# A change to a kernel

A Trainium2 kernel in raw Bass. Each change is traced through the code before it is run; then its result is given, and at the end why.

## The inputs

From the reference program:

~~~python
D_MODEL = 1024
BATCH = 1
SEQ = 1024
DEPTH = 1
DEC_BATCH = 8
DEC_SEQ = 1
PAST_LEN = 2048
PAGE_SIZE = 128
MLA_HEADS = 8
QK_NOPE = 64
QK_ROPE = 32
QK_HEAD = QK_NOPE + QK_ROPE
V_HEAD = 64
Q_LORA = 256
KV_LORA = 256
ROPE_THETA = 10000.0
Q_BLOCK = 128
MLA_SCALE = QK_HEAD ** -0.5
C_CONV = 512
CONV_W = 31
MEM_TOKENS = 256
MEM_HEADS = 4
MEM_HD = 128
MEM_W = MEM_HEADS * MEM_HD
MEM_SCALE = MEM_HD ** -0.5
N_BRANCH = 3
IN_COLS = Q_LORA + KV_LORA + QK_ROPE + 2 * C_CONV + MEM_W + N_BRANCH * D_MODEL
N_EXPERTS = 64
TOP_K = 8
D_EXPERT = 256
D_SHARED = 256
ROUTED_SCALE = 2.5
MOE_BLOCK = 128
EPS = 1e-6
kernel_name = 'mla_conformer_memory_moe_decode_step'
~~~

The reference program's inputs, by name, type and shape:

~~~text
x_prompt: float32 [1, 1024, 1024]
x_sample: float32 [8, 1, 1024]
mem_prompt: float32 [1, 256, 1024]
cache_latent: float32 [1, 160, 128, 256]
cache_krope: float32 [1, 160, 128, 32]
state_conv: float32 [1, 8, 30, 512]
cache_mem_k: float32 [1, 8, 256, 4, 128]
cache_mem_v: float32 [1, 8, 256, 4, 128]
page_table: int32 [8, 16]
g_attn_norm: float32 [1, 1024]
w_in: float32 [1, 1024, 5152]
g_q_lora: float32 [1, 256]
w_uq: float32 [1, 256, 768]
g_q_mla: float32 [1, 96]
g_kv_lora: float32 [1, 256]
w_uk: float32 [1, 256, 8, 64]
w_uv: float32 [1, 256, 8, 64]
g_k_mla: float32 [1, 96]
w_o_mla: float32 [1, 512, 1024]
w_dw: float32 [1, 31, 512]
b_dw: float32 [1, 512]
g_conv_ln: float32 [1, 512]
b_conv_ln: float32 [1, 512]
w_conv_out: float32 [1, 512, 1024]
g_mem_norm: float32 [1, 1024]
w_mem_kv: float32 [1, 1024, 1024]
g_q_mem: float32 [1, 128]
g_k_mem: float32 [1, 128]
w_o_mem: float32 [1, 512, 1024]
w_out: float32 [1, 1024, 1024]
g_ffn_norm: float32 [1, 1024]
w_router: float32 [1, 1024, 64]
b_router: float32 [1, 64]
w_e_gate: float32 [1, 64, 1024, 256]
w_e_up: float32 [1, 64, 1024, 256]
w_e_down: float32 [1, 64, 256, 1024]
w_s_gate: float32 [1, 1024, 256]
w_s_up: float32 [1, 1024, 256]
w_s_down: float32 [1, 256, 1024]
~~~

## The kernel

This version passes the check below. Parts that the changes do not touch are left out, as marked.

~~~python
from contextlib import ExitStack
import numpy as np
import concourse.bass as bass
from concourse import mybir
F32 = mybir.dt.float32
BF16 = mybir.dt.bfloat16
I32 = mybir.dt.int32
ALU = mybir.AluOpType
ACT = mybir.ActivationFunctionType
AX = mybir.AxisListType
P = 128
D = 1024
KD = D // P
SEQ = 1024
NT = SEQ // P
DB = 8
TOK = SEQ + DB
# ... lines 18 to 22 left out
KC = CC // P
CW = 31
HIST = CW - 1
# ... lines 26 to 30 left out
NPAGE = PAST // PAGE
NPHYS = DB * NPAGE + (DB * NPAGE + 3) // 4
NE, TOPK, DE = 64, 8, 256
# ... lines 34 to 39 left out
SC_MEM = MHD ** -0.5
def spread(ap, n, at=1):
    v = ap.unsqueeze(at)
    shape = list(v.shape)
    shape[at] = n
    return v.broadcast_to(shape)
class Core:
    def __init__(self, nc):
        self.nc = nc
        self.stack = ExitStack()
# ... lines 50 to 58 left out
    def sb(self, name, shape, dt=F32):
        return self.stack.enter_context(self.nc.sbuf_tensor(name, shape, dt))
    def ps(self, name, cols=512, dt=F32):
        return self.stack.enter_context(self.nc.psum_tensor(name, [P, cols], dt))
    def sem(self, name):
        self.sems.append(self.nc.alloc_semaphore(name))
        return self.sems[-1]
    def start_at_one(self, engine, sems, names):
        for name in names.split():
            engine.sem_inc(sems[name], 1)
# ... lines 69 to 73 left out
        cleared = c.sem("buffers_cleared")
# ... lines 75 to 99 left out
        pT = c.ps("mem_pT", 1024)
        pK = c.ps("mem_pK")
        pV = c.ps("mem_pV")
        x_in, w_in, g_in, next_in = c.sem("mem_x_in"), c.sem("mem_w_in"), c.sem("mem_g_in"), c.sem("mem_next_in")
        squares, mean, rsq = c.sem("mem_squares"), c.sem("mem_mean"), c.sem("mem_rsq")
        h_ready, hT_psum, hT_ready, kv_psum = c.sem("mem_h_ready"), c.sem("mem_hT_psum"), c.sem("mem_hT_ready"), c.sem("mem_kv_psum")
# ... lines 106 to 190 left out
class Steps:
    def __init__(self, sem, t, per):
        self.sem, self.base, self.per, self.n = sem, t * per, per, 0
    def mark(self, instruction):
        instruction.then_inc(self.sem, 1)
        self.n += 1
    def wait(self, engine):
        engine.wait_ge(self.sem, self.base + self.n)
    def end(self):
        assert self.n == self.per, (self.n, self.per)
# ... lines 201 to 228 left out
        mask = c.sb("mask", [P, SEQ])
# ... lines 230 to 246 left out
        pT = c.ps("pT", 1024)
# ... lines 248 to 260 left out
        S = {n: c.sem("t_" + n) for n in names}
        LOOPS = range(0, NT - 2, 2)
        VS = 16
# ... lines 264 to 382 left out
                    v.tensor_scalar(h[:, :], x[:, :], r1[:, 0:1], None, ALU.mult).then_inc(S["h_ready"], 1)
# ... lines 384 to 452 left out
                        v.sem_inc(S["passed"], 1)
# ... lines 454 to 581 left out
def stage_conv(nc, a, o, keep):
    GROUPS = ((0, 512), (512, 512), (SEQ, DB))
# ... lines 584 to 598 left out
        last = c.sb("last_rows", [HIST, CC])
# ... lines 600 to 602 left out
        pU, pG, pM = c.ps("pU", 1024), c.ps("pG", 1024), c.ps("pM", 1024)
        pX, pT = c.ps("pX"), c.ps("pTc")
        w_in = [c.sem(f"c_w_in{i}") for i in range(KC)]
        S = {n: c.sem("c_" + n) for n in """small_in state_in cleared u_psum sig_ready glu_ready taps_psum taps_ready
            state_psum state_ready tap conv_s mean_psum mean_ready centred squares var_psum sqrt_ready recip normed
            conv_ready last_psum last_ready stored state_moved""".split()}
# ... lines 609 to 722 left out
def stage_sample(nc, a, o, keep):
    LC = LORA + 1
    NG = NPAGE // 4
    JH = NPAGE * NHEAD
    MJ = MT // P
    with Core(nc) as c:
# ... lines 729 to 732 left out
        table = c.sb("pages", [1, DB * NPAGE], I32)
# ... lines 734 to 758 left out
        half = c.sb("half", [P, JH])
        rk = c.sb("rk", [P, NPAGE, NHEAD])
# ... lines 761 to 776 left out
        pT = c.ps("pTs", 1024)
        pK = [c.ps("pKs0"), c.ps("pKs1")]
        pS, pX, pC, pR = c.ps("pSs"), c.ps("pXs"), c.ps("pCs"), c.ps("pRs")
        S = {n: c.sem("s_" + n) for n in """w_in table_in set_v set_a set_p set_d cleared kr_sq rot_v rot_ready krT_psum krT_ready
            cT_psum cT_ready kn_psum sq_ready ss_ready s_psum n_ready r_ready s_ready sT_psum m1_ready m1T_psum m2_ready
            mb_psum centred p_ready ctx_psum den ctx_ready ctxT_psum ctxT_ready mkT_psum mkT_ready ms_psum
            ms_ready used mo_ready end_psum end_v new_in passed passed_p""".split()}
# ... lines 784 to 786 left out
        with c.block() as block:
# ... lines 788 to 840 left out
                def take(b, g):
                    act.wait_ge(S["cT_psum"], NG * b + g + 1)
                    if g >= 2:
                        act.wait_ge(S["kn_psum"], NPAGE * b + 4 * (g - 1))
                    else:
                        act.wait_ge(S["s_psum"], 1 + b)
                    act.activation(cT[g % 2][:, :, :, :], pT[:, :].rearrange("p (n k q) -> p n k q", n=4, k=KL), ACT.Copy).then_inc(S["cT_ready"], 1)
# ... lines 848 to 968 left out
            def _(pe):
                I = keep.ident
                pe.wait_ge(S["w_in"], 48)
                for half_ in range(2):
                    pe.wait_ge(S["set_a"], half_)
                    for h in range(4):
                        for k in range(KL):
                            at = (h * KL + k) * P
# ... lines 977 to 983 left out
                for i in range(4):
                    for h in range(NHEAD):
                        at = (i * NHEAD + h) * DB
# ... lines 987 to 991 left out
                for k in range(KL):
                    for h in range(NHEAD):
                        at = (k * NHEAD + h) * DB
# ... lines 995 to 997 left out
                def turn(p, g):
                    for i in range(4):
                        for k in range(KL):
                            mm = pe.transpose(pT[:, (i * KL + k) * P:(i * KL + k + 1) * P], lat[p][:, 4 * g + i, k * P:(k + 1) * P], I[:, :])
                    mm.then_inc(S["cT_psum"], 1)
# ... lines 1003 to 1067 left out
                    pe.sem_inc(S["passed"], 1)
# ... lines 1069 to 1086 left out
def stage_merge(nc, a, keep):
    GROUPS = tuple((i * (TOK // 3), TOK // 3) for i in range(3))
    NU = 3 * len(GROUPS)
    with Core(nc) as c:
        wg = [c.sb(f"w_gate{p}", [P, 3, KD, P]) for p in range(2)]
# ... lines 1092 to 1095 left out
        pG = [c.ps(f"pGate{i}") for i in range(3)]
        pY = [c.ps(f"pBranch{i}") for i in range(3)]
        S = {n: c.sem("m_" + n) for n in "o_in o_sample unit_psum sig_ready unit_used gated".split()}
        w_in = [c.sem(f"m_w_in{p}") for p in range(2)]
        w_used = c.sem("m_w_used")
        with c.block() as block:
# ... lines 1102 to 1132 left out
            def _(v):
                v.sem_inc(S["unit_used"], 3)
                with v.Fori(0, KD // 2) as j:
                    for p in range(2):
                        cc = 2 * j + p
                        for u in range(NU):
                            at, n = GROUPS[u // 3]
                            merged = keep.mergedT[:, cc, at:at + n]
                            done = 2 * 3 * cc + 2 * (u // 3)
# ... lines 1142 to 1150 left out
            def _(pe):
                branch = (lambda at, n, k: oT[:, 0, k, at:at + n], lambda at, n, k: keep.convT[:, k, at:at + n], lambda at, n, k: oT[:, 1, k, at:at + n])
                with pe.Fori(0, KD // 2) as j:
                    for p in range(2):
                        pe.wait_ge(w_in[p], 96 * j + 96)
                        for u in range(NU):
                            at, n = GROUPS[u // 3]
# ... lines 1158 to 1167 left out
                        pe.wait_ge(S["unit_psum"], NU * (2 * j + p) + NU)
                        pe.sem_inc(w_used, 1)
# ... lines 1170 to 1176 stand in the diff
        w_out = c.sb("w_out", [P, KD, D])
        w_r = c.sb("w_router", [P, KD, NE])
        w_sgu = c.sb("w_sgu", [P, KD, 2 * DE])
# ... lines 1180 to 1182 left out
        before = c.sb("before", [P, P])
        ones = c.sb("ones_f", [P, P])
        valid = c.sb("valid", [P, 2])
# ... lines 1186 to 1200 left out
        mask = c.sb("chosen", [P, NE])
        wsum = c.sb("wsum", [P, 1])
        wr = c.sb("wrecip", [P, 1])
        wt = c.sb("weights", [P, NE])
        cum = c.sb("cum", [P, NE])
        rk = c.sb("rank_raw", [P, NE])
        sg = c.sb("sh_sig", [P, DE])
# ... lines 1208 to 1214 stand in the diff
        pX, pT, pD = c.ps("pXf", 1024), c.ps("pTf", 1024), c.ps("pDf", 1024)
        pR, pGU = c.ps("pRf"), c.ps("pGUf")
# ... lines 1217 to 1229 stand in the diff
                                 a["w_out"][0].rearrange("(k p) n -> p k n", p=P)[:, :, half * 512:(half + 1) * 512]).then_inc(w_out_in[half], 16)
                sp.dma_start(w_r[:, :, :], a["w_router"][0].rearrange("(k p) n -> p k n", p=P)).then_inc(S["w_in"], 16)
                sp.dma_start(w_sgu[:, :, 0:DE], a["w_s_gate"][0].rearrange("(k p) n -> p k n", p=P)).then_inc(S["w_in"], 16)
                sp.dma_start(w_sgu[:, :, DE:2 * DE], a["w_s_up"][0].rearrange("(k p) n -> p k n", p=P)).then_inc(S["w_in"], 16)
                sp.dma_start(w_sd[:, :, :], a["w_s_down"][0].rearrange("(k p) n -> p k n", p=P)).then_inc(S["w_in"], 16)
# ... lines 1235 to 1253 left out
                sp.wait_ge(S["h2_stored"], 1 + 16 * NTT)
                sp.wait_ge(S["acc_stored"], 1 + 16 * NTT)
                sp.wait_ge(S["trash_in"], 16 * 2 * (TRASH // 64))
            @block.gpsimd
            def _(pool):
# ... lines 1259 to 1270 stand in the diff
                        act.wait_ge(S["x_cleared"], 1)
                    act.activation(mT[:, :, 0:width], keep.mergedT[:, :, cols], ACT.Copy).then_inc(S["mT_ready"], 1)
# ... lines 1273 to 1291 left out
                with act.Fori(0, NT // 2 - 1) as j:
                    for p in range(2):
                        t = 2 * j + p
                        tile(t, p, bass.ds((t + 1) * P, P), P)
                tile(NT - 2, 0, slice(SEQ - P, SEQ), P)
                tile(NT - 1, 1, slice(SEQ, TOK), DB)
# ... lines 1298 to 1306 stand in the diff
                    if not first:
                        v.wait_ge(S["acc_ready"], t)
                    v.tensor_tensor(x2s[p][:, :], pX[:, :], x[:, :], ALU.add).then_inc(S["x2_ready"], 1)
                    v.wait_ge(S["squares"], t + 1)
                    v.tensor_scalar(n1[:, :], ss[:, :], 1.0 / D, EPS, ALU.mult, ALU.add).then_inc(S["mean"], 1)
# ... lines 1312 to 1314 left out
                def tile(t, p, sample=0, last=False):
                    own = Steps(S["steps"], t, VS)
# ... lines 1317 to 1319 left out
                    v.sem_inc(S["passed"], 1)
                    own.mark(v.max(out=m8[:, :], in_=bi[:, :]))
                    own.wait(v)
                    v.sem_inc(S["passed"], 1)
# ... lines 1324 to 1330 left out
                    own.wait(v)
                    own.mark(v.tensor_reduce(wsum[:, :], wt[:, :], AX.X, ALU.add))
                    own.wait(v)
                    own.mark(v.tensor_scalar(wsum[:, :], wsum[:, :], 1e-30 if sample else 0.0, None, ALU.add))
# ... lines 1335 to 1368 stand in the diff
                        tile(2 * j + p, p)
                tile(NT - 2, 0)
                v.wait_ge(S["x2_psum"], 1 + NT)
                v.wait_ge(S["x2_ready"], 1 + NT)
                v.memset(mT[:, :, :], 0.0)
# ... lines 1374 to 1386 stand in the diff
                def project(t):
                    pe.wait_ge(S["mT_ready"], t + 1)
# ... lines 1389 to 1394 left out
                def tile(t, last=False):
                    pe.wait_ge(S["h2_ready"], t + 1)
                    pe.wait_ge(S["shT_ready"], 1 + t)
                    for k in range(KD):
# ... lines 1399 to 1408 stand in the diff
                    pe.wait_ge(S["sh_ready"], 1 + 2 * t)
# ... lines 1410 to 1426 left out
                    mm.then_inc(S["down_psum"], 1)
                project(0)
                with pe.Fori(0, NT) as t:
# ... lines 1430 to 1461 stand in the diff
            return eng.value_load(keep.passes[0:1, 0:1], min_val=1, max_val=-(-TOK // CAP))
        def over_experts(eng, start, body, end=None):
            n = passes_of(eng)
            with eng.Fori(0, n) as q:
                if start:
                    start(q)
                with eng.Fori(0, NE // W - 1) as j:
                    for r in range(W):
                        body(q, j, r, False)
                for r in range(W):
                    body(q, NE // W - 1, r, True)
# ... lines 1473 to 1657 stand in the diff
    keep = Keep()
# ... lines 1659 to 1664 stand in the diff
        keep.mergedT = top.sb("mergedT", [P, KD, TOK])
        with Core(nc) as mid:
# ... lines 1667 to 1688 left out
            keep.oT_s = mid.sb("oT_s", [P, 4, DB])
# ... lines 1690 to 1697 stand in the diff
def constants():
    positions = np.arange((NPAGE + 1) * P)
    positions[PAST:] = PAST
    rates = (10000.0 ** (-np.arange(ROPE // 2, dtype=np.float32) / (ROPE // 2))).astype(np.float32)
# ... lines 1702 to 1708 stand in the diff
        sin=np.concatenate([sin, sin], 1),
# ... lines 1710 to 1719 stand in the diff
        "w_dw", "b_dw", "g_conv_ln", "b_conv_ln", "w_conv_out", "g_mem_norm", "w_mem_kv", "g_q_mem", "g_k_mem", "w_o_mem",
        "w_out", "g_ffn_norm", "w_router", "b_router", "w_e_gate", "w_e_up", "w_e_down", "w_s_gate", "w_s_up", "w_s_down"]
# ... lines 1722 to 1745 left out
~~~

## The check

Each version is built for the chip and then run in the instruction-level simulator with its race detector on. The run must end, and the outputs must be finite and agree with the reference within bounds. A version can fail by a data race, a semaphore race, a deadlock, NaN or inf, wrong values, a read of memory that it has not written, or a refusal by the build. The simulator fills memory that was never written with NaN and refuses most reads of bytes that still belong to an earlier tile.

## Change 1, to the kernel above

~~~diff
--- before.py
+++ after.py
@@ -1170,7 +1170,10 @@
 CAP = 192
 TRASH = CAP
 ROWS = TOK + TRASH
-BIG = 1.0e6
+GR = 32
+NG_E = CAP // GR
+GT = -(-(-(-TOK // GR)) // NG_E) * NG_E
+ROUND = 12582912.0
 def stage_mixer(nc, a, keep):
     NTT = NT + 1
     with Core(nc) as c:
@@ -1208,7 +1211,17 @@
         sgg = c.sb("sh_gate", [P, DE])
         sh = c.sb("sh_h", [P, DE])
         shT = c.sb("sh_hT", [P, 2, P])
-        cst = c.sb("val_consts", [P, NTT, 3])
+        tokid = c.sb("token_ids", [P, NTT])
+        ebase = c.sb("expert_base", [P, NE])
+        kth = c.sb("kth", [P, TOPK])
+        pre = [c.sb(f"prefix{i}", [P, GR + NE]) for i in range(2)]
+        posm = c.sb("chosen_place", [P, NE])
+        sel = c.sb("place_hot", [P, TOPK, NE])
+        picked = c.sb("picked", [P, TOPK, NE])
+        dest = c.sb("record_place", [P, NE])
+        dest8 = c.sb("record_place8", [P, TOPK])
+        dest_i = [c.sb(f"record_row{p}", [P, TOPK], I32) for p in range(2)]
+        rec = [c.sb(f"record{p}", [P, TOPK, 2]) for p in range(2)]
         thr = c.sb("thresholds", [1, 6])
         over = c.sb("over", [1, 6])
         cmax = c.sb("cmax", [1, 2])
@@ -1217,13 +1230,17 @@
         w_out_in = [c.sem(f"f_w_out_in{half}") for half in range(2)]
         S = {n: c.sem("f_" + n) for n in """w_in small_in set_p trash_in x_in x_cleared mT_ready x2_psum x2_ready squares
             mean rsq h2_ready h2_stored hT_psum hT_ready route_psum sc_ready steps mask_ready rank_psum tab_ready
-            sig_ready sh_ready shT_psum shT_ready down_psum acc_ready acc_stored count passed""".split()}
-        VS = 13
+            sig_ready sh_ready shT_psum shT_ready down_psum acc_ready acc_stored count passed
+            table_filled rec_ready rec_stored rec_done places""".split()}
+        VS = 8
+        VP = 15
         with c.block() as block:
             @block.sync
             def _(sp):
+                sp.dma_start(keep.table, a["k_table"]).then_inc(S["table_filled"], 16)
                 for dst, src in ((g_f[:, :], a["g_ffn_norm"][0].partition_broadcast(P)), (b_r[:, :], a["b_router"][0].partition_broadcast(P)),
-                                 (before[:, :], a["k_before"]), (valid[:, :], a["k_valid"]), (cst[:, :, :], a["k_vals"]), (thr[:, :], a["k_thresholds"])):
+                                 (before[:, :], a["k_before"]), (valid[:, :], a["k_valid"]), (thr[:, :], a["k_thresholds"]),
+                                 (tokid[:, :], a["k_tokid"]), (ebase[:, :], a["k_ebase"]), (kth[:, :], a["k_kth"])):
                     sp.dma_start(dst, src).then_inc(S["small_in"], 16)
                 for half in range(2):
                     sp.dma_start(w_out[:, :, half * 512:(half + 1) * 512],
@@ -1259,12 +1276,28 @@
                 pool.memset(ones[:, :], 1.0).then_inc(S["set_p"], 1)
                 pool.memset(zero[:, :], 0.0).then_inc(S["set_p"], 1)
                 pool.memset(cum[:, :], 0.0).then_inc(S["set_p"], 1)
-                with pool.Fori(0, NTT) as t:
+                def norm(t):
                     pool.wait_ge(S["mean"], t + 1)
                     pool.tensor_tensor(r1[:, :], n1[:, :], keep.mhalf[:, 0:1], ALU.pow).then_inc(S["rsq"], 1)
+                def record(t, p, rows):
+                    pool.wait_ge(S["rec_ready"], t + 1)
+                    pool.sem_inc(S["passed"], 1)
+                    for k in range(TOPK):
+                        pool.indirect_dma_start(out=keep.table, out_offset=bass.IndirectOffsetOnAxis(ap=dest_i[p][0:rows, k:k + 1], axis=0),
+                                                in_=rec[p][0:rows, k, :], in_offset=None).then_inc(S["rec_stored"], 16)
+                    pool.wait_ge(S["rec_stored"], 128 * t + 128)
+                    pool.sem_inc(S["rec_done"], 1)
+                norm(0)
+                pool.wait_ge(S["table_filled"], 16)
+                with pool.Fori(0, NT // 2) as j:
+                    for p in range(2):
+                        norm(2 * j + p + 1)
+                        record(2 * j + p, p, P)
+                record(NT, 0, DB)
             @block.scalar
             def _(act):
                 c.start_at_one(act, S, "x2_ready x2_psum tab_ready h2_stored acc_stored shT_ready count sh_ready acc_ready")
+                act.sem_inc(S["rec_done"], 2)
                 def take_merged(t, cols, width):
                     act.wait_ge(S["x2_psum"], 1 + t)
                     if width < P:
@@ -1298,9 +1331,10 @@
                 tile(NT, 0, None, 0)
             @block.vector
             def _(v):
-                v.wait_ge(S["small_in"], 96)
+                v.wait_ge(S["small_in"], 128)
                 v.wait_ge(S["set_p"], 3)
-                v.tensor_copy(keep.vals[:, :, 0:3, :], spread(cst[:, :, :], NE, 3))
+                for buf in pre:
+                    v.memset(buf[:, 0:GR], 0.0)
                 def head(t, p, first=False):
                     v.wait_ge(S["x_in"], 16 * t + 16)
                     v.wait_ge(S["x2_psum"], 1 + t + 1)
@@ -1335,34 +1369,50 @@
                     own.wait(v)
                     own.mark(v.reciprocal(wr[:, :], wsum[:, :]))
                     own.wait(v)
-                    own.mark(v.tensor_scalar(wt[:, :], wt[:, :], wr[:, 0:1], 2.5, ALU.mult, ALU.mult))
-                    own.wait(v)
-                    for i in range(3, 6):
-                        part = keep.vals[:, t, i, :]
-                        if i < 5:
-                            own.mark(v.tensor_copy(part, wt[:, :]))
-                            own.wait(v)
-                            own.mark(v.tensor_tensor(wt[:, :], wt[:, :], part, ALU.subtract))
-                            own.wait(v)
-                        else:
-                            v.tensor_copy(part, wt[:, :]).then_inc(S["tab_ready"], 1)
+                    v.tensor_scalar(wt[:, :], wt[:, :], wr[:, 0:1], 2.5, ALU.mult, ALU.mult).then_inc(S["tab_ready"], 1)
                     v.wait_ge(S["sig_ready"], t + 1)
                     v.tensor_tensor(sgg[:, :], sg[:, :], pGU[:, 0:DE], ALU.mult).then_inc(S["sh_ready"], 1)
                     v.wait_ge(S["sh_ready"], 1 + 2 * t + 1)
                     v.tensor_tensor(sh[:, :], sgg[:, :], pGU[:, DE:2 * DE], ALU.mult).then_inc(S["sh_ready"], 1)
                     if not last:
                         head(t + 1, 1 - p)
+                    own.end()
+                    place = Steps(S["places"], t, VP)
+                    place.mark(v.tensor_copy(pre[0][:, GR:], mask[:, :]))
+                    for i in range(6):
+                        place.wait(v)
+                        place.mark(v.tensor_tensor(pre[(i + 1) % 2][:, GR:], pre[i % 2][:, GR:], pre[i % 2][:, GR - 2 ** i:GR + NE - 2 ** i], ALU.add))
+                    place.wait(v)
+                    place.mark(v.tensor_tensor(posm[:, :], pre[0][:, GR:], mask[:, :], ALU.mult))
+                    place.wait(v)
+                    v.tensor_tensor(sel[:, :, :], spread(posm[:, :], TOPK), spread(kth[:, :], NE, 2), ALU.is_equal)
                     v.wait_ge(S["rank_psum"], t + 1)
                     v.tensor_tensor(rk[:, :], pR[:, 128:128 + NE], cum[:, :], ALU.add).then_inc(S["count"], 1)
-                    v.wait_ge(S["count"], 1 + 3 * t + 1)
-                    v.tensor_tensor(cum[:, :], pR[:, 256:256 + NE], cum[:, :], ALU.add)
-                    v.scalar_tensor_tensor(rk[:, :], rk[:, :], BIG, mask[:, :], ALU.add, ALU.mult).then_inc(S["count"], 1)
-                    v.wait_ge(S["count"], 1 + 3 * t + 2)
-                    v.tensor_scalar(keep.rank[:, t, :], rk[:, :], -BIG, None, ALU.add).then_inc(S["count"], 1)
+                    v.wait_ge(S["count"], 1 + 2 * t + 1)
+                    v.tensor_tensor(cum[:, :], pR[:, 256:256 + NE], cum[:, :], ALU.add).then_inc(S["count"], 1)
+                    place.mark(v.tensor_scalar(dest[:, :], rk[:, :], 0.5 - GR / 2, 1.0 / GR, ALU.add, ALU.mult))
+                    place.wait(v)
+                    place.mark(v.tensor_scalar(dest[:, :], dest[:, :], ROUND, None, ALU.add))
+                    place.wait(v)
+                    v.scalar_tensor_tensor(rk[:, :], rk[:, :], float(NE * GT), ebase[:, :], ALU.mult, ALU.add)
+                    place.mark(v.tensor_scalar(dest[:, :], dest[:, :], -ROUND, 1.0 - GR * NE * GT, ALU.add, ALU.mult))
+                    place.wait(v)
+                    place.mark(v.tensor_tensor(dest[:, :], dest[:, :], rk[:, :], ALU.add))
+                    place.wait(v)
+                    place.mark(v.tensor_tensor(picked[:, :, :], sel[:, :, :], spread(dest[:, :], TOPK), ALU.mult))
+                    place.wait(v)
+                    place.mark(v.tensor_reduce(dest8[:, :], picked[:, :, :], AX.X, ALU.add))
+                    place.wait(v)
+                    v.wait_ge(S["rec_done"], t + 1)
+                    v.tensor_copy(dest_i[p][:, :], dest8[:, :])
+                    v.tensor_copy(rec[p][:, :, 0], tokid[:, t:t + 1].broadcast_to([P, TOPK]) if isinstance(t, int) else tokid[:, bass.ds(t, 1)].broadcast_to([P, TOPK]))
+                    place.mark(v.tensor_tensor(picked[:, :, :], sel[:, :, :], spread(wt[:, :], TOPK), ALU.mult))
+                    place.wait(v)
+                    v.tensor_reduce(rec[p][:, :, 1], picked[:, :, :], AX.X, ALU.add).then_inc(S["rec_ready"], 1)
+                    place.end()
                     v.wait_ge(S["down_psum"], t + 1)
                     v.wait_ge(S["acc_stored"], 1 + 16 * t)
                     v.tensor_tensor(acc[:, :], pD[:, :], x2s[p][:, :], ALU.add).then_inc(S["acc_ready"], 1)
-                    own.end()
                 head(0, 0, first=True)
                 with v.Fori(0, NT // 2 - 1) as j:
                     for p in range(2):
@@ -1374,13 +1424,13 @@
                 v.memset(x[:, :], 0.0).then_inc(S["x_cleared"], 1)
                 tile(NT - 1, 1)
                 tile(NT, 0, sample=1, last=True)
-                v.wait_ge(S["count"], 1 + 3 * NTT)
+                v.wait_ge(S["count"], 1 + 2 * NTT)
                 v.tensor_reduce(cmax[:, 0:1], cum[0:1, :], AX.X, ALU.max).then_inc(S["count"], 1)
-                v.wait_ge(S["count"], 1 + 3 * NTT + 1)
+                v.wait_ge(S["count"], 1 + 2 * NTT + 1)
                 v.tensor_scalar(over[:, :], thr[:, :], cmax[:, 0:1], None, ALU.is_lt).then_inc(S["count"], 1)
-                v.wait_ge(S["count"], 1 + 3 * NTT + 2)
+                v.wait_ge(S["count"], 1 + 2 * NTT + 2)
                 v.tensor_reduce(cmax[:, 1:2], over[:, :], AX.X, ALU.add).then_inc(S["count"], 1)
-                v.wait_ge(S["count"], 1 + 3 * NTT + 3)
+                v.wait_ge(S["count"], 1 + 2 * NTT + 3)
                 v.tensor_copy(keep.passes[:, :], cmax[:, 1:2]).then_inc(S["count"], 1)
             @block.tensor
             def _(pe):
@@ -1399,10 +1449,10 @@
                         mm = pe.transpose(pT[:, k * P:(k + 1) * P], h2[:, k * P:(k + 1) * P], keep.ident[:, :])
                     mm.then_inc(S["hT_psum"], 1)
                     pe.wait_ge(S["w_in"], 64)
-                    pe.wait_ge(S["small_in"], 96)
+                    pe.wait_ge(S["small_in"], 128)
                     pe.wait_ge(S["set_p"], 3)
                     pe.wait_ge(S["hT_ready"], t + 1)
-                    pe.wait_ge(S["count"], 1 + 3 * t)
+                    pe.wait_ge(S["count"], 1 + 2 * t)
                     for k in range(KD):
                         mm = pe.matmul(pR[:, 0:NE], hT[:, k, :], w_r[:, k, :], start=k == 0, stop=k == KD - 1)
                     mm.then_inc(S["route_psum"], 1)
@@ -1430,32 +1480,35 @@
                     tile(t)
                 tile(NT, last=True)
 def stage_experts(nc, a, o, keep):
-    NTT = NT + 1
     CB = CAP - P
+    CQ = D // 4
     W = 4
-    Y0 = 8
+    Y0 = 3 * W
     with Core(nc) as c:
-        wgu = [c.sb(f"we_gu{p}", [P, KD, 2 * DE]) for p in range(2)]
-        wd = [c.sb(f"we_d{p}", [P, 2, D]) for p in range(2)]
-        xg = [c.sb(f"xg{p}", [P, 2, D]) for p in range(2)]
+        wg = [c.sb(f"we_g{p}", [P, KD, DE]) for p in range(W)]
+        wu = [c.sb(f"we_u{p}", [P, KD, DE]) for p in range(W)]
+        wd = [c.sb(f"we_d{p}", [P, 2, D]) for p in range(W)]
+        xg = [c.sb(f"xg{p}", [P, NG_E, CQ]) for p in range(2)]
         xT = [c.sb(f"xT{p}", [P, KD, CAP]) for p in range(2)]
         yb = [c.sb(f"yb{p}", [P, 2, D]) for p in range(2)]
-        slots = c.sb("slots", [P, CAP])
-        trash = c.sb("trash", [P, 2])
-        hot = c.sb("hot", [P, NTT, CAP], BF16)
-        row = c.sb("row", [P, 2, 6])
-        idxf = c.sb("idxf", [P, 2])
-        idx = [c.sb(f"idx{i}", [P, 2], I32) for i in range(W)]
-        wc = [c.sb(f"wc{i}", [P, 2]) for i in range(W)]
-        sg = c.sb("sg", [P, 2, CAP])
-        gs = c.sb("gs", [P, 2, CAP])
-        h = c.sb("h_e", [P, 2, CAP])
-        pT = [c.ps(f"pTe{i}") for i in range(2)]
+        tab = c.sb("slot_table", [GR, NE, NG_E, 2])
+        rows4 = c.sb("quarter_rows", [P, NE, NG_E], I32)
+        rows1 = c.sb("slot_rows", [P, NE, 2], I32)
+        share = c.sb("slot_weights", [P, NE, 2])
+        primer = c.sb("primer", [P, 2, TOPK])
+        gi = [c.sb(f"gather_rows{r}", [P, NG_E], I32) for r in range(W)]
+        si = [c.sb(f"add_rows{r}", [P, 2], I32) for r in range(W)]
+        wc = [c.sb(f"wc{r}", [P, 2]) for r in range(W)]
+        sg = [c.sb(f"silu{p}", [P, 2, CAP]) for p in range(2)]
+        h = [c.sb(f"h_e{p}", [P, 2, CAP]) for p in range(2)]
+        pG = [c.ps(f"pGe{p}") for p in range(2)]
+        pU = [c.ps(f"pUe{p}") for p in range(2)]
         pY = [c.ps(f"pYe{i}") for i in range(2)]
-        pG, pU, pI = c.ps("pGe"), c.ps("pUe"), c.ps("pIe")
-        S = {n: c.sem("e_" + n) for n in """const_in cleared hot_ready tbl_psum steps idx_ready xT_psum xT_ready gu_psum
-            sig_ready gate_ready h_ready y_psum y_vec y_act passed copied slots_moved rows_added""".split()}
-        w_in = [c.sem(f"e_w_in{p}") for p in range(2)]
+        pZ = c.ps("pZe")
+        S = {n: c.sem("e_" + n) for n in """table_in rows_ready gi_ready si_ready g_psum u_psum silu_ready h_ready xT_ready y_psum y_act y_vec
+            rows_added passed copied""".split()}
+        gu_in = [c.sem(f"e_gu_in{p}") for p in range(W)]
+        d_in = [c.sem(f"e_d_in{p}") for p in range(W)]
         x_in = [c.sem(f"e_x_in{p}") for p in range(2)]
         added = [c.sem(f"e_added{g}") for g in range(2)]
         def passes_of(eng):
@@ -1473,185 +1526,175 @@
                 if end:
                     end(q)
             return n
+        n_of = (P, CB)
+        quarter = keep.h_dram.rearrange("t (a n) -> (t a) n", a=4)
         with c.block() as block:
             @block.sync
             def _(sp):
-                sp.dma_start(slots[:, :], a["k_slots"]).then_inc(S["const_in"], 16)
-                sp.dma_start(trash[:, :], a["k_trash"]).then_inc(S["const_in"], 16)
+                def table(q):
+                    sp.wait_ge(S["y_psum"], Y0 + 3 * NE * q)
+                    sp.dma_start(tab[:, :, :, :], keep.table.rearrange("(i e g) v -> i e g v", i=GR, e=NE)[:, :, bass.ds(NG_E * q, NG_E), :]).then_inc(S["table_in"], 16)
                 def load(q, j, r, last):
                     e = W * j + r
-                    p = r % 2
-                    sp.wait_ge(S["y_psum"], 4 * (NE * q + e) + 4)
-                    row_ = e if last else bass.ds(e, 1)
-                    for dst, name in ((wgu[p][:, :, 0:DE], "w_e_gate"), (wgu[p][:, :, DE:2 * DE], "w_e_up"), (wd[p][:, :, :], "w_e_down")):
-                        src = a[name][0][e:e + 1] if last else a[name][0][row_]
-                        sp.dma_start(dst, src.rearrange("o (k p) n -> p (o k) n", p=P)).then_inc(w_in[p], 16)
+                    sp.wait_ge(S["y_psum"], 3 * (NE * q + e) + 3)
+                    for dst, name, sem in ((wg[r][:, :, :], "w_e_gate", gu_in[r]), (wu[r][:, :, :], "w_e_up", gu_in[r]), (wd[r][:, :, :], "w_e_down", d_in[r])):
+                        src = a[name][0][e:e + 1] if last else a[name][0][bass.ds(e, 1)]
+                        layout = "o (k p) n -> p (o k) n" if name == "w_e_down" else "o (p k) n -> p (o k) n"
+                        sp.dma_start(dst, src.rearrange(layout, p=P)).then_inc(sem, 16)
                     if r == W - 1:
                         sp.sem_inc(S["passed"], 1)
-                n = over_experts(sp, None, load)
+                n = over_experts(sp, table, load)
                 for g in range(2):
-                    sp.wait_ge(added[g], n * (16 * NE))
+                    sp.wait_ge(added[g], n * (16 * NE) + 16)
                 for i in range(4):
                     sp.dma_start(o["y_prompt"][i * 256:(i + 1) * 256, :], keep.acc_dram[i * 256:(i + 1) * 256, :]).then_inc(S["copied"], 16)
                 sp.dma_start(o["y_sample"], keep.acc_dram[SEQ:TOK, :]).then_inc(S["copied"], 16)
                 sp.wait_ge(S["copied"], 80)
             @block.gpsimd
             def _(pool):
-                n_of = (P, CB)
-                def gather(q, j, r):
-                    u = NE * q + W * j + r
-                    pool.wait_ge(S["idx_ready"], 1 + u + 1)
-                    pool.wait_ge(S["xT_psum"], 1 + 4 * u)
+                for g in range(2):
+                    pool.dma_start(primer[:, g, :], a["k_kth"]).then_inc(added[g], 16)
+                def gather(q, j, r, ahead):
+                    u = NE * q + W * j + r + ahead
+                    s = (r + ahead) % W
+                    pool.wait_ge(S["gi_ready"], u + 1)
+                    pool.wait_ge(S["xT_ready"], 1 + u)
                     pool.sem_inc(S["passed"], 1)
-                    for g in range(2):
-                        pool.indirect_dma_start(out=xg[r % 2][0:n_of[g], g, :], out_offset=None, in_=keep.h_dram[:, :],
-                                                in_offset=bass.IndirectOffsetOnAxis(ap=idx[r % W][0:n_of[g], g:g + 1], axis=0)).then_inc(x_in[r % 2], 16)
+                    for g in range(NG_E):
+                        pool.indirect_dma_start(out=xg[s % 2][:, g, :], out_offset=None, in_=quarter,
+                                                in_offset=bass.IndirectOffsetOnAxis(ap=gi[s][:, g:g + 1], axis=0)).then_inc(x_in[s % 2], 16)
                 def start(q):
-                    gather(q, 0, 0)
-                    gather(q, 0, 1)
+                    for ahead in range(3):
+                        gather(q, 0, 0, ahead)
                 def body(q, j, r, last):
                     u = NE * q + W * j + r
-                    if not (last and r >= W - 2):
-                        gather(q, j, r + 2)
-                    for g in range(2):
-                        pool.wait_ge(S["y_vec"], 1 + 2 * u + g + 1)
-                        pool.wait_ge(S["y_act"], 1 + 2 * u + g + 1)
-                        pool.sem_inc(S["passed"], 1)
-                        pool.indirect_dma_start(out=keep.acc_dram[:, :], out_offset=bass.IndirectOffsetOnAxis(ap=idx[r][0:n_of[g], g:g + 1], axis=0),
-                                                in_=yb[r % 2][0:n_of[g], g, :], in_offset=None, compute_op=ALU.add).then_inc(added[g], 16)
+                    if not (last and r >= W - 3):
+                        gather(q, j, r, 3)
                     for g in range(2):
                         pool.wait_ge(added[g], 16 * u + 16)
                     pool.sem_inc(S["rows_added"], 1)
+                    for g in range(2):
+                        if g == 0:
+                            pool.wait_ge(S["y_act"], 3 + 3 * u + 2)
+                        else:
+                            pool.wait_ge(S["y_act"], 3 + 3 * u + 3)
+                            pool.wait_ge(S["y_vec"], 1 + u + 1)
+                        pool.sem_inc(S["passed"], 1)
+                        pool.indirect_dma_start(out=keep.acc_dram[:, :], out_offset=bass.IndirectOffsetOnAxis(ap=si[r][0:n_of[g], g:g + 1], axis=0),
+                                                in_=yb[r % 2][0:n_of[g], g, :], in_offset=None, compute_op=ALU.add).then_inc(added[g], 16)
                 over_experts(pool, start, body)
             @block.scalar
             def _(act):
                 act.sem_inc(S["rows_added"], 1)
-                act.sem_inc(S["xT_psum"], 4)
-                c.start_at_one(act, S, "xT_psum rows_added tbl_psum idx_ready xT_ready h_ready y_vec y_act")
-                def take(q, j, r):
+                act.sem_inc(S["h_ready"], 2)
+                act.sem_inc(S["y_act"], 3)
+                act.sem_inc(S["y_vec"], 1)
+                act.sem_inc(S["xT_ready"], 2)
+                def silu(q, j, r):
                     u = NE * q + W * j + r
-                    for s in range(4):
-                        act.wait_ge(S["xT_psum"], 5 + 4 * u + s + 1)
-                        act.activation(xT[r % 2][:, 2 * s:2 * s + 2, :], pT[s % 2][:, 0:2 * CAP].rearrange("p (k n) -> p k n", k=2), ACT.Copy).then_inc(S["xT_ready"], 1)
+                    act.wait_ge(S["g_psum"], u + 1)
+                    act.wait_ge(S["h_ready"], u + 1)
+                    act.activation(sg[r % 2][:, :, :], pG[r % 2][:, 0:2 * CAP].rearrange("p (f n) -> p f n", f=2), ACT.Silu).then_inc(S["silu_ready"], 1)
                 def body(q, j, r, last):
                     u = NE * q + W * j + r
-                    act.wait_ge(S["gu_psum"], u + 1)
-                    act.activation(sg[:, :, :], pG[:, 0:2 * CAP].rearrange("p (f n) -> p f n", f=2), ACT.Sigmoid).then_inc(S["sig_ready"], 1)
                     if not (last and r == W - 1):
-                        take(q, j, r + 1)
+                        silu(q, j + (r + 1) // W, (r + 1) % W)
                     act.wait_ge(S["rows_added"], 1 + u)
-                    for g in range(2):
-                        n = (P, CB)[g]
-                        act.wait_ge(S["y_psum"], Y0 + 4 * u + 2 * g + 2)
-                        act.activation(yb[r % 2][0:n, g, 512:D], pY[1][0:n, :], ACT.Copy, scale=wc[r][0:n, g:g + 1]).then_inc(S["y_act"], 1)
-                over_experts(act, lambda q: take(q, 0, 0), body)
+                    act.wait_ge(S["si_ready"], u + 1)
+                    for half in range(2):
+                        act.wait_ge(S["y_psum"], Y0 + 3 * u + half + 1)
+                        act.activation(yb[r % 2][:, 0, half * 512:(half + 1) * 512], pY[half][:, :], ACT.Copy, scale=wc[r][:, 0:1]).then_inc(S["y_act"], 1)
+                    act.wait_ge(S["y_psum"], Y0 + 3 * u + 3)
+                    act.activation(yb[r % 2][0:CB, 1, 512:D], pZ[CB:2 * CB, :], ACT.Copy, scale=wc[r][CB:2 * CB, 1:2]).then_inc(S["y_act"], 1)
+                over_experts(act, lambda q: silu(q, 0, 0), body)
             @block.vector
             def _(v):
-                v.memset(pI[:, :], 0.0).then_inc(S["cleared"], 1)
-                v.wait_ge(S["const_in"], 32)
-                def table(q, j, r, last=False):
-                    e = W * j + r
-                    u = NE * q + e
-                    v.wait_ge(S["tbl_psum"], 1 + u)
-                    rank = keep.rank[:, :, e:e + 1] if isinstance(e, int) else keep.rank[:, :, bass.ds(e, 1)]
-                    v.tensor_tensor(hot[:, :, :], spread(slots[:, :], NTT), rank.broadcast_to([P, NTT, CAP]), ALU.is_equal).then_inc(S["hot_ready"], 1)
-                def rows(q, j, r):
+                def rows(q):
+                    v.wait_ge(S["table_in"], 16 * q + 16)
+                    v.wait_ge(S["y_act"], 3 + 3 * NE * q)
+                    for i in range(4):
+                        at = slice(GR * i, GR * i + GR)
+                        v.tensor_scalar(rows4[at, :, :], tab[:, :, :, 0], 4.0, float(i), ALU.mult, ALU.add)
+                        v.tensor_copy(rows1[at, :, 0], tab[:, :, i, 0])
+                        v.tensor_copy(share[at, :, 0], tab[:, :, i, 1])
+                        v.tensor_copy(rows1[at, :, 1], tab[:, :, 4 + i % 2, 0])
+                        e = v.tensor_copy(share[at, :, 1], tab[:, :, 4 + i % 2, 1])
+                    e.then_inc(S["rows_ready"], 1)
+                    v.wait_ge(S["rows_ready"], q + 1)
+                def of(e):
+                    return slice(e, e + 1) if isinstance(e, int) else bass.ds(e, 1)
+                def gather_ring(q, j, r, ahead):
+                    v.tensor_copy(gi[(r + ahead) % W][:, :], rows4[:, of(W * j + r + ahead), :].rearrange("p o g -> p (o g)")).then_inc(S["gi_ready"], 1)
+                def add_ring(q, j, r, ahead):
+                    s = (r + ahead) % W
+                    v.tensor_copy(si[s][:, :], rows1[:, of(W * j + r + ahead), :].rearrange("p o g -> p (o g)"))
+                    v.tensor_copy(wc[s][:, :], share[:, of(W * j + r + ahead), :].rearrange("p o g -> p (o g)")).then_inc(S["si_ready"], 1)
+                def turn(q, j, r, uses):
                     u = NE * q + W * j + r
-                    own = Steps(S["steps"], u, 4)
-                    v.wait_ge(S["tbl_psum"], 1 + u + 1)
-                    own.mark(v.tensor_copy(row[:, :, :], pI[:, 0:12].rearrange("p (g n) -> p g n", g=2)))
-                    own.wait(v)
-                    own.mark(v.scalar_tensor_tensor(row[:, :, 2], row[:, :, 2], -1.0, trash[:, :], ALU.add, ALU.mult))
-                    own.wait(v)
-                    v.tensor_reduce(wc[r % W][:, :], row[:, :, 3:6], AX.X, ALU.add)
-                    own.mark(v.tensor_reduce(idxf[:, :], row[:, :, 0:3], AX.X, ALU.add))
-                    own.wait(v)
-                    own.mark(v.tensor_copy(idx[r % W][:, :], idxf[:, :]))
-                    own.wait(v)
-                    own.end()
-                    v.sem_inc(S["idx_ready"], 1)
+                    p = r % 2
+                    v.wait_ge(x_in[p], 16 * NG_E * uses + 16 * NG_E)
+                    v.transpose(xT[p][:, :, :].rearrange("p c (g i) -> p g c i", g=NG_E), xg[p][:, :, :].rearrange("p g (j c) -> p g c j", c=KD)).then_inc(S["xT_ready"], 1)
+                def gate(q, j, r):
+                    u = NE * q + W * j + r
+                    v.wait_ge(S["silu_ready"], u + 1)
+                    v.wait_ge(S["u_psum"], u + 1)
+                    v.tensor_tensor(h[r % 2][:, :, :], sg[r % 2][:, :, :], pU[r % 2][:, 0:2 * CAP].rearrange("p (f n) -> p f n", f=2), ALU.mult).then_inc(S["h_ready"], 1)
                 def start(q):
-                    table(q, 0, 0)
-                    rows(q, 0, 0)
-                    table(q, 0, 1)
-                    rows(q, 0, 1)
+                    rows(q)
+                    for ahead in range(3):
+                        gather_ring(q, 0, 0, ahead)
+                    add_ring(q, 0, 0, 0)
+                    turn(q, 0, 0, NE // 2 * q)
+                    turn(q, 0, 1, NE // 2 * q)
+                    gate(q, 0, 0)
                 def body(q, j, r, last):
                     u = NE * q + W * j + r
-                    ahead = not (last and r >= W - 2)
-                    if ahead:
-                        table(q, j, r + 2)
-                    v.wait_ge(S["sig_ready"], u + 1)
-                    v.tensor_tensor(gs[:, :, :], sg[:, :, :], pG[:, 0:2 * CAP].rearrange("p (f n) -> p f n", f=2), ALU.mult).then_inc(S["gate_ready"], 1)
-                    v.wait_ge(S["gate_ready"], u + 1)
-                    v.tensor_tensor(h[:, :, :], gs[:, :, :], pU[:, 0:2 * CAP].rearrange("p (f n) -> p f n", f=2), ALU.mult).then_inc(S["h_ready"], 1)
+                    if not (last and r >= W - 3):
+                        gather_ring(q, j, r, 3)
+                    if not (last and r == W - 1):
+                        add_ring(q, j, r, 1)
+                    if not (last and r >= W - 2):
+                        turn(q, j + (r + 2) // W, (r + 2) % W, NE // 2 * q + W // 2 * j + (r + 2) // 2)
+                    if not (last and r == W - 1):
+                        gate(q, j + (r + 1) // W, (r + 1) % W)
                     v.wait_ge(S["rows_added"], 1 + u)
-                    if ahead:
-                        rows(q, j, r + 2)
-                    for g in range(2):
-                        n = (P, CB)[g]
-                        v.wait_ge(S["y_psum"], Y0 + 4 * u + 2 * g + 1)
-                        v.tensor_scalar(yb[r % 2][0:n, g, 0:512], pY[0][0:n, :], wc[r][0:n, g:g + 1], None, ALU.mult).then_inc(S["y_vec"], 1)
-                def end(q):
-                    v.wait_ge(S["tbl_psum"], 1 + NE * q + NE)
-                    v.tensor_scalar(slots[:, :], slots[:, :], float(CAP), None, ALU.add).then_inc(S["slots_moved"], 1)
-                    v.wait_ge(S["slots_moved"], q + 1)
-                over_experts(v, start, body, end)
+                    v.wait_ge(S["si_ready"], u + 1)
+                    v.wait_ge(S["y_psum"], Y0 + 3 * u + 3)
+                    v.tensor_scalar(yb[r % 2][0:CB, 1, 0:512], pZ[0:CB, :], wc[r][0:CB, 1:2], None, ALU.mult).then_inc(S["y_vec"], 1)
+                over_experts(v, start, body)
             @block.tensor
             def _(pe):
                 pe.sem_inc(S["y_psum"], Y0)
-                pe.wait_ge(S["cleared"], 1)
-                n_of = ((0, P), (P, CB))
-                def table(q, j, r):
-                    e = W * j + r
-                    u = NE * q + e
-                    pe.wait_ge(S["hot_ready"], u + 1)
-                    pe.wait_ge(S["idx_ready"], 1 + u)
-                    for g, (at, n) in enumerate(n_of):
-                        for t in range(NTT):
-                            col = keep.vals[:, t, :, e:e + 1] if isinstance(e, int) else keep.vals[:, t, :, bass.ds(e, 1)]
-                            mm = pe.matmul(pI[0:n, 6 * g:6 * g + 6], hot[:, t, at:at + n], col.rearrange("p c o -> p (c o)"), start=t == 0, stop=t == NTT - 1)
-                    mm.then_inc(S["tbl_psum"], 1)
-                def turn(q, j, r, uses):
+                def gate_up(q, j, r):
                     u = NE * q + W * j + r
-                    pe.wait_ge(x_in[r % 2], 32 * uses + 32)
-                    for s in range(4):
-                        if s >= 2:
-                            pe.wait_ge(S["xT_ready"], 1 + 4 * u + s - 1)
-                        else:
-                            pe.wait_ge(S["xT_ready"], 1 + 4 * u)
-                        for k in range(2):
-                            for g, (at, n) in enumerate(n_of):
-                                kk = 2 * s + k
-                                mm = pe.transpose(pT[s % 2][:, k * CAP + at:k * CAP + at + n], xg[r % 2][0:n, g, kk * P:(kk + 1) * P], keep.ident[0:n, 0:n])
-                        mm.then_inc(S["xT_psum"], 1)
-                def start(q):
-                    table(q, 0, 0)
-                    table(q, 0, 1)
-                    turn(q, 0, 0, NE // 2 * q)
-                def body(q, j, r, last):
-                    u = NE * q + W * j + r
-                    p = r % 2
-                    uses = NE // 2 * q + W // 2 * j + r // 2
-                    pe.wait_ge(w_in[p], 48 * uses + 48)
-                    pe.wait_ge(S["xT_ready"], 1 + 4 * u + 4)
-                    pe.wait_ge(S["h_ready"], 1 + u)
-                    for dst, base in ((pG, 0), (pU, DE)):
+                    pe.wait_ge(gu_in[r], 32 * (NE // W * q + j) + 32)
+                    pe.wait_ge(S["xT_ready"], 2 + u + 1)
+                    pe.wait_ge(S["h_ready"], u + 1)
+                    for dst, w, done in ((pG, wg, "g_psum"), (pU, wu, "u_psum")):
                         for f in range(2):
                             for k in range(KD):
-                                mm = pe.matmul(dst[:, f * CAP:(f + 1) * CAP], wgu[p][:, k, base + f * P:base + (f + 1) * P], xT[p][:, k, :], start=k == 0, stop=k == KD - 1)
-                    mm.then_inc(S["gu_psum"], 1)
-                    if not (last and r >= W - 2):
-                        table(q, j, r + 2)
+                                mm = pe.matmul(dst[r % 2][:, f * CAP:(f + 1) * CAP], w[r][:, k, f * P:(f + 1) * P], xT[r % 2][:, k, :], start=k == 0, stop=k == KD - 1)
+                        mm.then_inc(S[done], 1)
+                def down(q, j, r):
+                    u = NE * q + W * j + r
+                    pe.wait_ge(d_in[r], 16 * (NE // W * q + j) + 16)
+                    pe.wait_ge(S["h_ready"], 2 + u + 1)
+                    for half in range(2):
+                        pe.wait_ge(S["y_act"], 3 * u + half + 1)
+                        for f in range(2):
+                            mm = pe.matmul(pY[half][:, :], h[r % 2][:, f, 0:P], wd[r][:, f, half * 512:(half + 1) * 512], start=f == 0, stop=f == 1)
+                        mm.then_inc(S["y_psum"], 1)
+                    pe.wait_ge(S["y_act"], 3 * u + 3)
+                    pe.wait_ge(S["y_vec"], u + 1)
+                    for f in range(2):
+                        for half in range(2):
+                            mm = pe.matmul(pZ[half * CB:(half + 1) * CB, :], h[r % 2][:, f, P:CAP], wd[r][:, f, half * 512:(half + 1) * 512], start=f == 0, stop=f == 1)
+                    mm.then_inc(S["y_psum"], 1)
+                def body(q, j, r, last):
                     if not (last and r == W - 1):
-                        turn(q, j, r + 1, NE // 2 * q + W // 2 * j + (r + 1) // 2)
-                    pe.wait_ge(S["h_ready"], 1 + u + 1)
-                    for g, (at, n) in enumerate(n_of):
-                        for half in range(2):
-                            pe.wait_ge(S["y_vec"] if half == 0 else S["y_act"], 1 + 2 * u + g)
-                            for f in range(2):
-                                mm = pe.matmul(pY[half][0:n, :], h[:, f, at:at + n], wd[p][:, f, half * 512:(half + 1) * 512], start=f == 0, stop=f == 1)
-                            mm.then_inc(S["y_psum"], 1)
-                over_experts(pe, start, body)
+                        gate_up(q, j + (r + 1) // W, (r + 1) % W)
+                    down(q, j, r)
+                over_experts(pe, lambda q: gate_up(q, 0, 0), body)
 class Keep:
     pass
 def program(nc, a, o):
@@ -1659,6 +1702,7 @@
     keep.o_dram = nc.dram_tensor("attention_out", [NT, P, 2, 4 * P], F32, kind="Internal").ap()
     keep.h_dram = nc.dram_tensor("tokens_normed", [ROWS, D], F32, kind="Internal").ap()
     keep.acc_dram = nc.dram_tensor("sums", [ROWS, D], F32, kind="Internal").ap()
+    keep.table = nc.dram_tensor("slot_records", [GR * NE * GT, 2], F32, kind="Internal").ap()
     with Core(nc) as top:
         keep.ident = top.sb("ident", [P, P])
         keep.mhalf = top.sb("minus_half", [P, 16])
@@ -1690,8 +1734,6 @@
             keep.moT_s = mid.sb("moT_s", [P, MH, DB])
             stage_sample(nc, a, o, keep)
             stage_merge(nc, a, keep)
-        keep.rank = top.sb("rank", [P, NT + 1, NE])
-        keep.vals = top.sb("vals", [P, NT + 1, 6, NE], BF16)
         keep.passes = top.sb("passes", [1, 1], I32)
         stage_mixer(nc, a, keep)
         stage_experts(nc, a, o, keep)
@@ -1702,7 +1744,6 @@
     angles = positions.astype(np.float32)[:, None] * rates[None]
     cos, sin = np.cos(angles), np.sin(angles)
     row, column, tile = np.arange(P), np.arange(SEQ), np.arange(NT + 1)
-    grid = np.zeros((P, NT + 1))
     made = dict(
         ident=np.eye(P),
         cos=np.concatenate([cos, cos], 1),
@@ -1710,10 +1751,11 @@
         mask=np.where(column[None, :] <= column[:, None], 0.0, -1e30),
         before=np.triu(np.ones((P, P)), 1),
         valid=np.stack([np.ones(P), row < DB], 1),
-        vals=np.stack([grid + P * tile[None], grid + row[:, None], grid + 1], 2),
-        thresholds=(CAP * np.arange(-(-TOK // CAP)))[None],
-        slots=np.broadcast_to(np.arange(CAP), (P, CAP)),
-        trash=-np.stack([TOK + row, TOK + P + row], 1))
+        tokid=P * tile[None] + row[:, None],
+        ebase=np.broadcast_to(GT * np.arange(NE), (P, NE)),
+        kth=np.broadcast_to(1 + np.arange(TOPK), (P, TOPK)),
+        table=np.broadcast_to(TOK + (GR * np.arange(GT)[None, None, :, None] + np.arange(GR)[:, None, None, None]) % TRASH, (GR, NE, GT, 1)).reshape(-1, 1) * [[1.0, 0.0]],
+        thresholds=(CAP * np.arange(-(-TOK // CAP)))[None])
     return {"k_" + name: np.ascontiguousarray(table, dtype=np.float32) for name, table in made.items()}
 _INS = ["x_prompt", "x_sample", "mem_prompt", "cache_latent", "cache_krope", "state_conv", "cache_mem_k", "cache_mem_v",
         "page_table", "g_attn_norm", "w_in", "g_q_lora", "w_uq", "g_q_mla", "g_kv_lora", "w_uk", "w_uv", "g_k_mla", "w_o_mla",
~~~

### Trace

1. Hunks in diff order.
- Constants: `BIG` goes; `GR`=32, `NG_E`=192/32=6 and `ROUND` arrive. 1032/32 rounds up to 33, so `GT`=36.
- Mixer buffers: `cst` goes; `tokid`, `ebase`, `kth`, `pre`, `posm`, `sel`, `picked`, `dest`, `dest8`, `dest_i`, `rec` arrive.
- Mixer semaphores: `table_filled rec_ready rec_stored rec_done places`; `VS` 13→8, `VP`=15.
- Sync: fill of `keep.table`; eight small loads.
- Pool: `norm` and `record`.
- Vector: places, `count` at two per tile.
- PE: waits of 128 and `1 + 2 * t`.
- Experts: rewritten, with rings of four, DVE transposes, seven PSUM tensors.
- Program and constants: `rank` and `vals` removed, table constants added.

2. Step counters. The removed marks are one on `wt` and two each for i=3,4, five in all: 13−5=8, equal to `VS`. For `VP`: copy 1, six adds 7, `posm` 8, three on `dest` 11, the add 12, `picked` 13, `dest8` 14, `picked` 15. The asserts hold.

3. Small loads: g_f, b_r, before, valid, thr, tokid, ebase, kth are eight, 128. Both printed waits say 128.

4. Is the prefix sum right? Shifts 1..32 read `pre[i % 2][:, GR - 2 ** i:...]`; the last begins at column 0, and columns 0:32 are zeroed in both buffers before the loop. Six rounds end in `pre[0]`. Times `mask`, it matches `kth` 1..8 for chosen experts. `posm` is waited for. `sel` has no mark, but later Vector marks are waited before `picked` reads it, and that queue is strict FIFO.

5. Is the record row exact? (rk−15.5)/32 lies within ±0.484 of the floor, so `ROUND` yields the floor f. Then f·(1−73728)+rk·2304+36e = (rk−32f)·2304+36e+f, the layout `(i e g)`. Products stay below 2.4M, under 2^24. rk=33, e=1 gives 2304+36+1, so i=1, e=1, g=1. Right.

6. `count`: `rk` raises it to 2+2t, waited before `cum` is rewritten; `cum` makes it 3+2t. PE's wait of 1+2t for tile t needs both reads of tile t−1. The final waits start at 1+18=19 and advance by one. No gap.

7. Reuse of `rec[p]`. `rec_done` starts at 2; tile 0 needs 1, tile 1 needs 2, tile 2 needs 3, hence record 0. Tile 8 needs 9, hence records 0..6; buffer 0 was last used by record 6. Pool runs norm(t+1) before record(t), and Vector runs head(t+1) before the places of t, so neither waits in a circle. Norm covers 0..8 and record 0..8, the last with 8 rows. Each record waits for 128t+128, all eight DMAs, before `rec_done`.

8. Table writes: Pool waits `table_filled` 16 before any scatter. Rows within one scatter differ, since tokens differ in rank or expert. k_table flattens to 73728×2, the shape of `keep.table`. Padding names TOK+(32c+i)%192: the 192 slots of one pass are distinct, below ROWS, with weight 0. All records are waited for before the stage ends.

9. Expert space: gate 32, up 32, down 32, xg 12, xT 12, yb 16, tab 3, rows and shares about 2.5, sg 3, h 3 KiB, near 148. With mergedT at 33 it is about 181 against 208. PSUM takes 7 of 8 banks.

10. Layout after transpose. Partition 32a+i of `xg` holds quarter a of slot (g,i), because `rows4` is 4·token+a. Input "(j c)" swapped per 32×32 block puts feature 256a+8j+c on partition 32a+j, namely 8p+c. Gate and up load as `(p k)`, matching; down stays `(k p)`, matching `h`. The transpose is fp32 to SBUF in 32×32 blocks; the Trainium skill gives VectorE exactly that block grid, without stating every dtype.

11. `pZ`: two 64-row outputs at partitions 0 and 64, groups interleaved as f0h0, f0h1, f1h0, f1h1. Would the second `start` clear the first's bits? The Trainium skill states that clearing is per bank and written quadrant; these are quadrants 0-1 and 2-3, so the groups are independent. ScalarE reads 64:128 while VectorE reads 0:64: different quadrants, no collision. `wc[64:128,1]` holds groups 4 and 5 again through `4 + i % 2`, agreeing with slots 128..191.

12. PE waits. y_psum starts at 12, +3 per expert; load of u=4 waits 15, expert 0 finished. down(1) waits y_act 4, 5, 6 and y_vec 2, all of expert 0's drains from an initial 3 and 1. gate_up(2) waits h_ready 3, so gate(0) has read pU and its silu has read pG. gate(2) overwrites `h[0]` read by down(0): u_psum 3 follows down(0), because matmuls complete in order.

13. `xT`: turn(u+2) in body u overwrites what gate_up(u) read; Vector passed gate(u) earlier, which waited u_psum u+1. Closed, u=0 included, by gate(0) in `start`.

14. Rings. gather(u+3) waits xT_ready u+4, that is 2 plus turns 0..u+1, so the slot of u+1 is free. `gi` of u−1 is overwritten in body u, after turn(u−1). `si` of u−3 is overwritten by add_ring(u+1) after Vector saw rows_added u: Pool bodies through u−2 completed adds through u−3. `yb` of u−2 is covered by rows_added 1+u. At u=63 the guards skip turns, gates and gathers beyond 63; uses for r=3 is 32q+2j+2, correct.

15. Could a start increment be confused? Vector's rows_added≥1 at u=0 might be met by Pool. Pool body 0 first needs xT_ready 4; Vector has at most three turns by then, so ScalarE's +2, issued after its rows_added increment, has landed. Ordered.

16. Deadlock. In body u Vector needs gather(u+2), which Pool issues in body u−1 after adds of u−2; those need down(u−2), ScalarE body u−2 and Vector body u−2, all earlier. silu(u+1) follows ScalarE body u−1, which needs down(u−1) and rows_added u, also earlier. For a second pass, the table DMA waits y_psum 12+192 and `rows` waits y_act 3+192; both end without Vector's next pass. q=5 reads groups 30..35 of 36.

17. `added`: the primer gives 16, so body u waits 16u+16 for adds through u−1; the final wait n·1024+16 agrees. Accumulating DMAs on one row are thereby ordered across experts, and g=0 and g=1 name distinct rows.

18. Forecast: no fault was established. The riskiest access is the `xT` rewrite by the Vector transpose, closed by `v.wait_ge(S["u_psum"], u + 1)` in the preceding `gate`. Remaining doubt lies in operand acceptance of the four-dimensional fp32 transpose and the quarter-row gather. A pass is expected.

Verdict before the run: it passes the check (chance of passing: 75 in 100).

### Result

The version passed the check. It also gave the right result on a Trainium2 chip.

## Why change 1 passed

A near version failed with a data race:

~~~text
RaceCondition: Single-core race (core 0)
READ(rank_raw) without proper synchronization with prior op WRITE(rank_raw) which is DVE instruction #1205, but this READ is only synchronized with DVE instructions through #1204.
Prior Instruction I-7964 : DVE TensorScalarPtr out=[dt.float32@rank_raw_set:[[64, 128], [1, 64]]] in=[dt.float32@rank_raw_set:[[64, 128], [1, 64]], 2304, dt.float32@expert_base_set:[[64, 128], [1, 64]]] op0=AluOpType.mult reverse0=False op1=AluOpType.add reverse1=False apply_transpose=False is_tensor_scalar_addr=False is_scalar_tensor_tensor=True is_tensor_tensor_scan=False negate_second_output=False 
[cut]
~~~

From that version to this one (the hunks that bear on the fault; 6 others are left out):

~~~diff
--- before.py
+++ after.py
@@ -1394,6 +1395,6 @@
                     place.mark(v.tensor_scalar(dest[:, :], dest[:, :], ROUND, None, ALU.add))
                     place.wait(v)
+                    v.scalar_tensor_tensor(rk[:, :], rk[:, :], float(NE * GT), ebase[:, :], ALU.mult, ALU.add)
                     place.mark(v.tensor_scalar(dest[:, :], dest[:, :], -ROUND, 1.0 - GR * NE * GT, ALU.add, ALU.mult))
-                    v.scalar_tensor_tensor(rk[:, :], rk[:, :], float(NE * GT), ebase[:, :], ALU.mult, ALU.add)
                     place.wait(v)
                     place.mark(v.tensor_tensor(dest[:, :], dest[:, :], rk[:, :], ALU.add))
~~~

The place that the near version broke is the unmarked write of `rk`. `v.scalar_tensor_tensor(rk[:, :], rk[:, :], float(NE * GT), ebase[:, :], ALU.mult, ALU.add)` increments no semaphore, yet `place.mark(v.tensor_tensor(dest[:, :], dest[:, :], rk[:, :], ALU.add))` reads its result on the same engine.

This version issues that write before `place.mark(v.tensor_scalar(dest[:, :], dest[:, :], -ROUND, 1.0 - GR * NE * GT, ALU.add, ALU.mult))`. The following `place.wait(v)` needs that mark, the eleventh of the tile, so it covers the earlier write too.

The near version had the two lines in the opposite order. The marked operation came first, so the wait could be met while the `rk` write was unfinished. The message names this: the write of `rank_raw` is DVE instruction #1205, and the read is synchronized only through #1204. Neither operation reads or writes the other's output, so swapping them leaves the arithmetic unchanged.

The rule shows in the message: a wait for a compute instruction's increment covers that instruction and the compute instructions before it on that engine, not a later one. The Trainium skill's VectorE page adds that the DRAIN does not make a same-engine read-after-write safe. The near version on a chip: not run.

The trace in hindsight. The forecast was right. Recounting gives 15 marks, `count` waits from 19, `rec_done` 9 at tile 8, near 148 KiB for the expert buffers and the ring distances as stated.

The step nearest the real risk is step 4, which closed the unmarked `sel` by later waited marks. Step 5 checked only the value of `rk`, not the order of its unmarked write before the waited mark; step 18 named the `xT` rewrite as riskiest instead. The reasons therefore miss the near version's fault.

Step 10 left the transpose dtype open. The pass and the right result on the chip settle that operand and the quarter-row gather for this kernel.

To carry over. When unmarked Vector writes sit among marked ones, check for each later same-engine read that the write stands at or before the instruction whose increment the intervening wait needs; a wait written after it in the code is not enough.
